# A change to a kernel

A Trainium2 kernel in raw Bass. Each change is traced through the code before it is run; then its result is given, and at the end why.

## The inputs

From the reference program:

~~~python
D_MODEL = 1024
BATCH = 1
SEQ = 256
DEPTH = 1
D_MIX = D_MODEL
HEAD_DIM = 64
SB_HEADS = 8
SB_WIDTH = SB_HEADS * HEAD_DIM
SG_HEADS = 8
SG_WIDTH = SG_HEADS * HEAD_DIM
D_IN = 3 * SB_WIDTH + 2 * SG_WIDTH
CHUNK = 128
Q_BLOCK = 128
N_GROUPS = 4
EXPERTS_PER_GROUP = 8
TOP_K = 2
D_EXPERT = 512
EPS = 1e-6
DA_HEADS = 4
DA_DIM = 64
NSA_HEADS = 8
NSA_GROUPS = 2
NSA_DIM = 64
NSA_CMP_BLOCK = 32
NSA_SEL_BLOCK = 64
NSA_TOPN = 16
NSA_WINDOW = 512
NSA_CMP_HIDDEN = 256
MEM_LEN = 256
CA_HEADS = 4
CA_DIM = 128
PEER_HEADS = 8
PEER_NKEYS = 128
PEER_EXPERTS = PEER_NKEYS * PEER_NKEYS
PEER_DKEY = 256
PEER_TOPK = 16
PEER_CHUNK = 128
DA_QK = DA_HEADS * 2 * DA_DIM
DA_V = DA_HEADS * 2 * DA_DIM
NSA_Q = NSA_HEADS * NSA_DIM
NSA_KV = 6 * NSA_GROUPS * NSA_DIM
NSA_G = NSA_HEADS * 3
IN_SIZES = (DA_QK, DA_QK, DA_V, NSA_Q, NSA_KV, NSA_G, D_MODEL, D_MODEL)
IN_TOTAL = DA_QK * 2 + DA_V + NSA_Q + NSA_KV + NSA_G + 2 * D_MODEL
_drawn_inputs = setup_inputs
def setup_inputs(seed=0):
    out = dict(first_inputs(seed))
    for name, value in second_inputs(seed + 1).items():
        if name != "x":
            out[name + "_2"] = value
    return out
def setup_inputs(seed=0):
    import zlib
    import numpy as np
    out = dict(_drawn_inputs(seed))
    spreads = {}
    factors = {'sg_norm_g': 4.612,
     'b_spatial': 3.265,
     'sb_out_norm_g': 3.105,
     'sg_out_norm_g': 3.976,
     'ffn_norm_g': 2.678,
     'b_router_group': 4.22,
     'b_router_expert': 4.327,
     'norm_mix_2': 4.17,
     'diff_subln_2': 5.756,
     'nsa_cmp_pos_2': 3.514,
     'nsa_ck_w1_2': 2.689,
     'nsa_ck_w2_2': 2.679,
     'norm_cross_2': 8.0,
     'norm_mem_2': 8.0,
     'norm_ffn_2': 45.961,
     'norm_final_2': 8.027}
    for name, (base, spread) in spreads.items():
        noise = np.random.default_rng([zlib.crc32(name.encode()), seed]).standard_normal(out[name].shape)
        drawn = base * np.exp(spread * noise) if base else spread * noise
        out[name] = __import__('jax').numpy.asarray(drawn.astype(out[name].dtype))
    for name, factor in factors.items():
        out[name] = (out[name] * factor).astype(out[name].dtype)
    return out
~~~

## The kernel

This version passes the check below. Parts that the changes do not touch are left out, as marked.

~~~python
from contextlib import ExitStack
import concourse.bass as bass
from concourse import mybir
F32 = mybir.dt.float32
F32R = mybir.dt.float32r
U32 = mybir.dt.uint32
ALU = mybir.AluOpType
ACT = mybir.ActivationFunctionType
AX = mybir.AxisListType.X
EPS = 1e-6
SLOTS = 64
LOWS_BEFORE_SUB = 45
TURN, TAKE = 50, 52
D = 1024
NC_CONST = dict(ident=128, tri=128, neg=128, m01=128, negu=128, neg1=128, one=128, dist=384, cmpb=128, cmpv=16,
                bd=512, esel=64, iota=128, sel=16, pst=16, plen=16)
NC_SMALL = dict(g_attn=8, g_mix=8, g_ffn=8, g_nmix=8, g_sub=1, g_cross=8, g_mem=8, g_peer=8, bsp=8, pos=32,
                lam=256, rb=36)
NC_ROWS = dict(sg=512, fin1=1024)
class Steps:
    def __init__(self, sem, names):
        self.sem, self.names, self.count = sem, list(names), 0
        self.value = {n: i + 1 for i, n in enumerate(self.names)}
        assert len(self.value) == len(self.names)
    def up(self, name):
        assert self.names[self.count] == name, (self.names[self.count], name)
        self.count += 1
        return self.sem, 1
    def at(self, name):
        return self.sem, self.value[name]
    def end(self):
        return self.sem, len(self.names)
class Own:
    def __init__(self, sem):
        self.sem, self.count = sem, 0
    def up(self):
        self.count += 1
        return self.sem, 1
    def at(self):
        return self.sem, self.count
class Bump:
    def __init__(self, t, lo, hi):
        self.t, self.at, self.hi = t, lo, hi
# ... lines 44 to 48 left out
def split_steps(u):
    return [f"{u}.{k}" for k in range(4)]
def program(nc, x, const, small, rows, w_in, w_sp, w_out, w_r, w_gate, w_up, w_down, mem, w_in2, ck1, ck2,
            w_a, w_b, w_out2, w_cq, w_ckv, w_co, w_pq, subk, peer_u, peer_v, fin2, out):
    with ExitStack() as ctx:
# ... lines 54 to 60 left out
        def sem(name):
            return ctx.enter_context(nc.semaphore(name))
        AR = sb("AR", [128, 8 * 4096])
        Wk = sb("Wk", [128, 9216])
        Hs = sb("Hs", [128, 2 * D])
        XSs = sb("XSs", [128, 2 * D])
        NTs = sb("NTs", [128, 8 * 256])
        CO = sb("CO", [128, sum(NC_CONST.values())])
        SM = sb("SM", [128, sum(NC_SMALL.values())])
        RW = sb("RW", [128, 2048])
        ST = sb("ST", [128, 64])
# ... lines 72 to 78 left out
                at += n
            return d
        co, sm, rw = parts(CO, NC_CONST), parts(SM, NC_SMALL), parts(RW, NC_ROWS)
        ident = co["ident"]
        H = Hs[:, :].rearrange("p (t d) -> p t d", t=2)
        XS = XSs[:, :].rearrange("p (t d) -> p t d", t=2)
        NT = NTs[:, :].rearrange("p (c t) -> p c t", c=8)
        WR = Wk[:, 8900:9188].rearrange("p (c n) -> p c n", c=8)
        HI = [rounded(f"HI{i}", "AR", (4 + i) * 4096, 4096) for i in range(2)]
        LO = [rounded(f"LO{i}", "AR", i * 4096, 4096) for i in range(4)]
        XHt, XLt = rounded("XH", "XSs", 0, 2048), rounded("XL", "NTs", 0, 2048)
        X2 = tuple(v[:, :].rearrange("p (c t) -> p c t", c=8) for v in (XHt, XLt))
# ... lines 91 to 99 left out
        ring = [sem(f"ring{i}") for i in range(7)]
        def piece(name, src, slot, half=None):
            ring_uses[slot] += 1
            loads[name] = (src, slot, half, (ring[slot], 16 * ring_uses[slot]))
        for n, (name, src) in enumerate((("in0", w_in[0]), ("in1", w_in[1]), ("in2", w_in[2]), ("in4", w_in[4]),
                                         ("in3", w_in[3]), ("out0", w_out[0]), ("out1", w_out[1]))):
# ... lines 106 to 110 left out
        for n, (name, src, half) in enumerate((
                ("b0", w_in2[0], 0), ("b1", w_in2[1], 1), ("b2", w_in2[2], 0), ("b3", w_in2[3], 1), ("b4", w_in2[4], 0),
                ("b5", w_in2[5], 1), ("ck0", ck1[0], None), ("ck1", ck1[1], None), ("b6", w_in2[6], 0), ("b7", w_in2[7], 1),
                ("b8", w_in2[8], 0), ("b9", w_in2[9], 1), ("wa", rows4(w_a), None), ("wb", rows4(w_b), None),
                ("kv0", w_ckv[0], 0), ("o20", w_out2[0], 1), ("o21", w_out2[1], 0), ("kv1", w_ckv[1], 1), ("cq", w_cq[0], 0),
                ("co", rows4(w_co), None), ("pq0", w_pq[0], 1), ("pq1", w_pq[1], 0), ("pq2", w_pq[2], 1), ("pq3", w_pq[3], 0))):
# ... lines 117 to 123 left out
        def load_piece(sp, name, behind=2):
# ... lines 125 to 127 left out
            src, dst = loads[name][0], raw(name)
            to = dst.rearrange("p (a n) -> p a n", a=src.shape[1]) if len(src.shape) == 3 else dst
            sp.dma_start(to, src).then_inc(*(arrived(name)[0], 16))
        def high_quarters(act, name, steps, quarters=range(4)):
            act.wait_ge(*arrived(name))
            w, hi = raw(name), HI[loads[name][2]][:, :]
            for k in quarters:
                cs = slice(1024 * k, 1024 * k + 1024)
                act.activation(hi[:, cs], w[:, cs], ACT.Copy).then_inc(*steps.up(f"{name}.{k}"))
        def low_quarters(eng, name, highs, steps, quarters=range(4)):
            w, hi, lo = raw(name), HI[loads[name][2]][:, :], LO[loads[name][1]][:, :]
            for k in quarters:
                cs = slice(1024 * k, 1024 * k + 1024)
                eng.wait_ge(*highs.at(f"{name}.{k}"))
                eng.tensor_tensor(lo[:, cs], w[:, cs], hi[:, cs].bitcast(F32), ALU.subtract).then_inc(*steps.up(f"{name}.{k}"))
# ... lines 143 to 152 left out
        def turned(pe, name, X, o, m, lows=None, xlows=None, tag=None):
# ... lines 154 to 162 left out
        def tokens(pe, name, X, o, tt, lows=None, xlows=None, tag=None, ncol=512):
            wh, wl = halves_of(name)
            xs = slice(tt * 128, tt * 128 + 128)
            for c in range(8):
# ... lines 167 to 170 left out
                t = three(pe, o, X[0][:, c, xs], X[1][:, c, xs], wh[:, c, 0:ncol], wl[:, c, 0:ncol], c == 0, c == 7)
            return t
        def matvec(pe, o, lhs, rhs, n):
# ... lines 174 to 189 stand in the diff
            for c in range(8):
                if c % 2 == 0:
                    dve.wait_ge(*highs.at(f"{tag}{c + 1}"))
                dve.scalar_tensor_tensor(X[1][:, c, :], chunk(c), 1.0 if gain is None else gain[:, c:c + 1],
                                         X[0][:, c, :].bitcast(F32), ALU.mult, ALU.subtract).then_inc(*steps.up(f"{tag}{c}"))
        def mean(dve, ss, width):
# ... lines 196 to 198 left out
        def square_sum_dve(dve, src, junk, ss):
            return dve.tensor_tensor_reduce(junk, src, src, 1.0, 0.0, ALU.mult, ALU.add, ss)
        def scaled(dve, o, i, s):
            return dve.tensor_scalar(o, i, s, None, ALU.mult)
        own, a_own = Own(sem("dve_own")), Own(sem("act_own"))
        eights = lambda tag: [f"{tag}{c}" for c in range(8)]
# ... lines 205 to 217 stand in the diff
                                     "r00", "r01", "r10", "r11"])
        a_pool = Steps(sem("a_pool"), ["ws"])
        wk = Bump(Wk, 0, 9200)
        w2 = Bump(AR, 6 * 4096, 8 * 4096)
# ... lines 222 to 224 left out
        MX = wk(2048, "p (t n) -> p t n", t=2)
# ... lines 226 to 230 left out
        def mixers_sp(sp):
# ... lines 232 to 242 left out
            sp.wait_ge(*a_pe.at("q3"))
            load_piece(sp, "in3")
            sp.wait_ge(*a_pe.at("k3"))
            load_piece(sp, "out0")
            sp.wait_ge(*a_pe.at("v1"))
            load_piece(sp, "out1")
        def mixers_pe(pe):
# ... lines 250 to 256 stand in the diff
                turned(pe, "in0", X2, P(m % 2)[:, 0:256], m, *((a_dve, a_dve, "x") if m == 0 else ())).then_inc(*a_pe.up(f"q{m}"))
            for m in range(4):
                if m >= 2:
                    pe.wait_ge(*a_act.at(f"k{m - 2}"))
                turned(pe, "in1", X2, P(2 + m % 2)[:, 0:256], m, *((a_dve,) if m == 0 else ())).then_inc(*a_pe.up(f"k{m}"))
            pe.wait_ge(*a_act.at("k3"))
            for b, (kt, qt) in enumerate(blocks):
# ... lines 264 to 267 left out
                t.then_inc(*a_pe.up(f"z{b}"))
# ... lines 269 to 287 left out
            t.then_inc(*a_pe.up("space"))
            A = T1.rearrange("p (b h t) -> p b h t", b=3, h=8)
            pe.wait_ge(*a_act.at("e2"))
            for h in range(8):
                i = h % 2 * 4 + h // 2
                cs = slice(h * 64, h * 64 + 64)
                mm(pe, P(0)[:, cs], A[:, 0, i, :], AV[:, 0, cs], True, True)
                mm(pe, P(1)[:, cs], A[:, 1, i, :], AV[:, 0, cs], True, False)
# ... lines 296 to 302 stand in the diff
                           *((a_dve, "m") if j + tt == 0 else ())).then_inc(*a_pe.up(f"r{j}{tt}"))
        def mixers_act(act):
            act.wait_ge(ld_x, 16)
            square_sum(act, H[:, 0, :], XS[:, 0, :], ST[:, 0:1]).then_inc(*a_act.up("sq"))
            act.wait_ge(*a_dve.at("mean"))
            act.activation(ST[:, 0:2], ST[:, 0:2], ACT.Sqrt).then_inc(*a_act.up("root"))
# ... lines 309 to 317 stand in the diff
                act.activation(aq[:, m, :], P(m % 2)[:, 0:256], ACT.Copy, scale=0.125).then_inc(*a_act.up(f"q{m}"))
            high_quarters(act, "in2", a_act)
            for m in range(4):
                act.wait_ge(*a_pe.at(f"k{m}"))
                act.activation(ak[:, m, :], P(2 + m % 2)[:, 0:256], ACT.Copy, scale=1.0).then_inc(*a_act.up(f"k{m}"))
            high_quarters(act, "in4", a_act)
            for b in range(3):
                act.wait_ge(*a_pe.at(f"z{b}"))
# ... lines 326 to 354 left out
            for b in range(3):
                l = T1[:, b * 1024:(b + 1) * 1024]
                if b == 1:
                    act.wait_ge(*a_pe.at("sum1"))
# ... lines 359 to 363 left out
            for tt in range(2):
                act.wait_ge(*a_pe.at("pv"))
                square_sum(act, P(tt), SPL[:, 1024 * tt:1024 * tt + 512], ST[:, 8 + tt:9 + tt])
                act.wait_ge(*a_dve.at("mx1u"))
                t = square_sum(act, MX[:, tt, 512:1024], SPL[:, 1024 * tt + 512:1024 * tt + 1024], ST[:, 10 + tt:11 + tt])
# ... lines 369 to 376 stand in the diff
            dve.wait_ge(*a_act.at("sq"))
            dve.wait_ge(*a_dve.at("ss"))
            mean(dve, ST[:, 0:2], D).then_inc(*a_dve.up("mean"))
            dve.wait_ge(*a_act.at("root"))
            dve.reciprocal(ST[:, 0:2], ST[:, 0:2]).then_inc(*a_dve.up("rstd"))
# ... lines 382 to 389 stand in the diff
                s = SPL[:, b * 1024:(b + 1) * 1024]
                dve.wait_ge(*a_act.at(f"ln{b}"))
                dve.scalar_tensor_tensor(s, P(2 * b, 2), 0.0, T1[:, b * 1024:(b + 1) * 1024], ALU.max, ALU.add).then_inc(
# ... lines 393 to 400 left out
            mean(dve, ST[:, 4:6], 512).then_inc(*a_dve.up("meanv"))
# ... lines 402 to 513 left out
        def experts_pe(pe):
# ... lines 515 to 537 left out
            def add(ex):
# ... lines 539 to 627 left out
        def route_dve(dve):
            steps = {
# ... lines 630 to 822 left out
        def first_end_dve(dve):
            dve.wait_ge(*m_dve.at("r11"))
            square_sum_dve(dve, H[:, 1, :], XS[:, 1, :], ST[:, 1:2]).then_inc(*m_dve.up("ss2"))
            dve.wait_ge(*m_act.at("sq2"))
            dve.wait_ge(*m_dve.at("ss2"))
            mean(dve, ST[:, 0:2], D).then_inc(*m_dve.up("mean2"))
# ... lines 829 to 831 left out
            for tt in range(2):
                t = dve.scalar_tensor_tensor(H[:, tt, :], H[:, tt, :], ST[:, tt:tt + 1], rw["fin1"], ALU.mult, ALU.mult)
            t.then_inc(*m_dve.up("normed"))
        def weighted(k):
# ... lines 836 to 842 stand in the diff
        b_dve_names = [*split_steps("b0"), "ss", "mean", "rstd", "xs1", *eights("x"), *split_steps("b1"), "lam0", "lam1",
                       *split_steps("b2"), *split_steps("b3"), *split_steps("b4"), *split_steps("b5")]
        pe_pieces = {2: "cmp", 4: "sel", 5: "key", 7: "spread", 9: "score", 14: "turnc", 16: "cmpv"}
# ... lines 846 to 848 left out
        for n in range(27):
# ... lines 850 to 862 left out
            for half in range(2):
# ... lines 864 to 872 left out
                if half == 0:
                    b_act_names += {11: ["osq0"], 12: ["osq1"], 13: ["oroot"]}.get(n, [])
                    b_dve_names += {13: ["omean", "orstd"], 14: ["oa"], 16: ["oat"]}.get(n, [])
# ... lines 876 to 882 stand in the diff
        b_dve_names += ["ssm", "meanm", *split_steps("b7"), "rstdm", "mem", *split_steps("b8"), *split_steps("b9")]
        b_dve_names += [*branch(0, ("sa", "sb", "sx")), *split_steps("kv0"), *eights("m"), *branch(1, ("sa", "sb", "sx")),
                        *split_steps("o20")]
        b_pe, b_act, b_dve = Steps(sem("b_pe"), b_pe_names), Steps(sem("b_act"), b_act_names), Steps(sem("b_dve"), b_dve_names)
        b_pool = Steps(sem("b_pool"), ["kp"])
        ld_c2 = sem("ld_c2")
# ... lines 889 to 912 left out
        SGA = w2(2048, "p (t n) -> p t n", t=2)
        SGB = w2(2048, "p (t n) -> p t n", t=2)
# ... lines 915 to 917 left out
        MM = RW[:, :].rearrange("p (t d) -> p t d", t=2)
        MX2 = tuple(rounded(n, "AR", at, 2048)[:, :].rearrange("p (c t) -> p c t", c=8)
# ... lines 920 to 939 left out
        def turn_bank(m):
            return 2 + (m // 2 if m < 8 else m) % 2
# ... lines 942 to 948 stand in the diff
                turned(pe, "b0", X2, P(m % 2)[:, 0:256], m, *((b_dve, b_dve, "x") if m == 0 else ())).then_inc(*b_pe.up(f"q{m}"))
            for m in range(4):
                if m >= 2:
                    pe.wait_ge(*b_act.at(f"k{m - 2}"))
                turned(pe, "b1", X2, P(2 + m % 2)[:, 0:256], m, *((b_dve,) if m == 0 else ())).then_inc(*b_pe.up(f"k{m}"))
            for tt in range(2):
                tokens(pe, "b2", X2, P(4 + tt), tt, *((b_dve,) if tt == 0 else ())).then_inc(*b_pe.up(f"va{tt}"))
            for name, tag, bank, before in (("b3", "qb", 0, "q"), ("b4", "kv", 2, "k")):
                for m in range(4):
                    pe.wait_ge(*b_act.at(f"{tag}{m - 2}" if m >= 2 else f"{before}{m + 2}"))
                    turned(pe, name, X2, P(bank + m % 2)[:, 0:256], m, *((b_dve,) if m == 0 else ())).then_inc(*b_pe.up(f"{tag}{m}"))
            for tt in range(2):
                tokens(pe, "b5", X2, P(6 + tt)[:, 0:280], tt, *((b_dve,) if tt == 0 else ()), ncol=280).then_inc(*b_pe.up(f"vb{tt}"))
# ... lines 962 to 1011 left out
            def values(n):
                p = PT[:, n % 4, :]
                pe.wait_ge(*b_act.at(f"pt{n}"))
                if n < 8:
                    cs = slice(n // 2 * 128, n // 2 * 128 + 128)
# ... lines 1017 to 1070 left out
            for tt in range(2):
                for j in range(2):
                    cs = slice(j * 512, j * 512 + 512)
                    if tt:
                        pe.wait_ge(*b_dve.at(f"sb0{j}"))
                    for o, w, bank, v in ((OAT, "wa", 4, "a"), (OBT, "wb", 6, "b")):
                        ws = raw(w).rearrange("p (c n) -> p c n", c=4)
                        matvec(pe, P(bank + j), lambda c: o[:, c, tt * 128:tt * 128 + 128], lambda c: ws[:, c, cs], 4).then_inc(
                            *b_pe.up(f"{v}{tt}{j}"))
# ... lines 1080 to 1086 stand in the diff
            square_sum(act, H[:, 0, :], XS[:, 0, :], ST[:, 0:1]).then_inc(*b_act.up("sq"))
            act.wait_ge(*b_dve.at("mean"))
# ... lines 1089 to 1096 stand in the diff
                for m in range(4):
                    act.wait_ge(*b_pe.at(f"{tag}{m}"))
                    act.activation(dst[:, m, :], P(bank + m % 2)[:, 0:256], ACT.Copy, scale=scale).then_inc(*b_act.up(f"{tag}{m}"))
# ... lines 1100 to 1103 left out
            for tt in range(2):
                act.wait_ge(*b_pe.at(f"va{tt}"))
                act.activation(VA[:, tt, :], P(4 + tt), ACT.Copy).then_inc(*b_act.up(f"va{tt}"))
# ... lines 1107 to 1166 left out
            square_sum(act, MM[:, 0, :], junk[:, 0, :], ST[:, 24:25]).then_inc(*b_act.up("sqm"))
            for j in range(4):
# ... lines 1169 to 1174 left out
                    act.activation(ST[:, 24:26], ST[:, 24:26], ACT.Sqrt).then_inc(*b_act.up("rootm"))
                for tt in range(2):
                    act.wait_ge(*b_pe.at(f"g{j}{tt}"))
# ... lines 1178 to 1185 stand in the diff
            square_sum_dve(dve, H[:, 1, :], XS[:, 1, :], ST[:, 1:2]).then_inc(*b_dve.up("ss"))
            dve.wait_ge(*b_act.at("sq"))
            dve.wait_ge(*b_dve.at("ss"))
            mean(dve, ST[:, 0:2], D).then_inc(*b_dve.up("mean"))
            dve.wait_ge(*b_act.at("root"))
            dve.reciprocal(ST[:, 0:2], ST[:, 0:2]).then_inc(*b_dve.up("rstd"))
            dve.wait_ge(*b_dve.at("rstd"))
            scaled(dve, XS[:, 1, :], H[:, 1, :], ST[:, 1:2]).then_inc(*b_dve.up("xs1"))
            turn_dve(dve, X2, sm["g_nmix"], b_act, b_dve, "x")
            low_quarters(dve, "b1", b_act, b_dve)
            lam = sm["lam"]
            for i in range(2):
                t = dve.tensor_tensor_reduce(S4[:, i, 0:64], lam[:, 128 * i:128 * i + 64], lam[:, 128 * i + 64:128 * i + 128], 1.0, 0.0,
                                             ALU.mult, ALU.add, lm[:, i:i + 1])
                t.then_inc(*b_dve.up(f"lam{i}"))
            dve.wait_ge(*b_act.at("lam"))
            dve.tensor_scalar(lm[:, 4:5], lm[:, 3:4], lm[:, 2:3], -0.2, ALU.subtract, ALU.add).then_inc(*own.up())
# ... lines 1203 to 1323 left out
            def branches(tt):
                for j in range(2):
                    cs = slice(j * 512, j * 512 + 512)
                    dve.wait_ge(*b_pe.at(f"a{tt}{j}"))
                    dve.tensor_tensor(SGA[:, tt, cs], SGA[:, tt, cs], P(4 + j), ALU.mult).then_inc(*b_dve.up(f"sa{tt}{j}"))
                    dve.wait_ge(*b_pe.at(f"b{tt}{j}"))
                    dve.tensor_tensor(SGB[:, tt, cs], SGB[:, tt, cs], P(6 + j), ALU.mult).then_inc(*b_dve.up(f"sb{tt}{j}"))
                    dve.wait_ge(*b_dve.at(f"sb{tt}{j}"))
                    dve.tensor_tensor(XS[:, tt, cs], SGA[:, tt, cs], SGB[:, tt, cs], ALU.add).then_inc(*b_dve.up(f"sx{tt}{j}"))
            branches(0)
            low_quarters(dve, "kv0", b_act, b_dve)
            turn_dve(dve, MX2, sm["g_mem"], b_act, b_dve, "m")
            branches(1)
            low_quarters(dve, "o20", b_act, b_dve)
# ... lines 1338 to 1344 stand in the diff
                                     "o0", "o1", *split_steps("pq0"), *split_steps("pq1")])
        c_dve = Steps(sem("c_dve"), [*eights("x"), *split_steps("o21"), "r00", "r01", *split_steps("kv1"),
                                     "r10", "r11", "ssz", "meanz", "rstdz", "zs", *split_steps("cq"), *eights("z"),
                                     "max", "negmax", "den", "soft", *split_steps("pq0"), *split_steps("pq1"),
# ... lines 1349 to 1364 left out
        def cross_pe(pe):
            for m in range(4):
                if m >= 2:
                    pe.wait_ge(*c_act.at(f"k{m - 2}"))
# ... lines 1369 to 1375 stand in the diff
                           *((c_dve, "x") if j + tt == 0 else ())).then_inc(*c_pe.up(f"r{j}{tt}"))
            for tt in range(2):
# ... lines 1378 to 1384 stand in the diff
            pe.wait_ge(*c_act.at("q3"))
            for tt in range(2):
                for h in range(4):
                    t = mm(pe, P(2 * tt + h // 2)[:, (h % 2) * 256:(h % 2) * 256 + 256], cqT[:, h, tt * 128:tt * 128 + 128],
                           ckT[:, h, :], True, True)
            t.then_inc(*c_pe.up("score"))
# ... lines 1391 to 1399 left out
            for h in range(4):
# ... lines 1401 to 1403 left out
                if h % 2:
                    t.then_inc(*c_pe.up(f"o{h // 2}"))
            pe.wait_ge(*c_act.at("o1"))
            pe.wait_ge(*arrived("co"))
            wo = raw("co").rearrange("p (c n) -> p c n", c=4)
            for j in range(2):
                for tt in range(2):
                    matvec(pe, P(2 + 2 * j + tt), lambda c: OT[:, c, tt * 128:tt * 128 + 128],
                           lambda c: wo[:, c, j * 512:j * 512 + 512], 4).then_inc(*c_pe.up(f"w{j}{tt}"))
        def cross_act(act):
# ... lines 1414 to 1421 stand in the diff
            act.wait_ge(*c_dve.at("r11"))
            square_sum(act, H[:, 0, :], XS[:, 0, :], ST[:, 0:1]).then_inc(*c_act.up("sqz"))
            act.wait_ge(*c_dve.at("meanz"))
            act.activation(ST[:, 0:2], ST[:, 0:2], ACT.Sqrt).then_inc(*c_act.up("rootz"))
            high_quarters(act, "cq", c_act)
# ... lines 1427 to 1434 stand in the diff
            act.wait_ge(*c_dve.at("negmax"))
            for a in range(8):
                t = act.activation(CS4[:, a // 4, a % 4, :], P(a // 2)[:, (a % 2) * 256:(a % 2) * 256 + 256], ACT.Exp,
                                   bias=cmx[:, a:a + 1], scale=csc, accum_out=cden[:, a:a + 1])
            t.then_inc(*c_act.up("soft"))
            for m in range(2):
                for pair in range(2):
                    act.wait_ge(*c_pe.at(f"turnp{2 * m + pair}"))
                    act.activation(CPT[:, m, 2 * pair:2 * pair + 2, :], P(4 + 2 * m + pair).rearrange("p (h t) -> p h t", h=2),
                                   ACT.Copy).then_inc(*c_act.up(f"pt{2 * m + pair}"))
            for i in range(2):
                act.wait_ge(*c_pe.at(f"o{i}"))
# ... lines 1447 to 1449 left out
        def cross_dve(dve):
            turn_dve(dve, X2, None, c_act, c_dve, "x")
            def residual(j):
                for tt in range(2):
                    h = H[:, tt, j * 512:(j + 1) * 512]
                    dve.wait_ge(*c_pe.at(f"r{j}{tt}"))
                    dve.tensor_tensor(h, P(4 + 2 * j + tt), h, ALU.add).then_inc(*c_dve.up(f"r{j}{tt}"))
# ... lines 1457 to 1460 left out
            dve.wait_ge(*c_dve.at("r11"))
            square_sum_dve(dve, H[:, 1, :], XS[:, 1, :], ST[:, 1:2]).then_inc(*c_dve.up("ssz"))
            dve.wait_ge(*c_act.at("sqz"))
            dve.wait_ge(*c_dve.at("ssz"))
            mean(dve, ST[:, 0:2], D).then_inc(*c_dve.up("meanz"))
            dve.wait_ge(*c_act.at("rootz"))
            dve.reciprocal(ST[:, 0:2], ST[:, 0:2]).then_inc(*c_dve.up("rstdz"))
            dve.wait_ge(*c_dve.at("rstdz"))
            for tt in range(2):
                t = scaled(dve, XS[:, tt, :], H[:, tt, :], ST[:, tt:tt + 1])
            t.then_inc(*c_dve.up("zs"))
            low_quarters(dve, "cq", c_act, c_dve)
            turn_dve(dve, X2, sm["g_cross"], c_act, c_dve, "z")
            dve.wait_ge(*c_pe.at("score"))
            dve.tensor_reduce(cmx, P(0, 4).rearrange("p (a n) -> p a n", n=256), AX, ALU.max).then_inc(*c_dve.up("max"))
            dve.wait_ge(*c_dve.at("max"))
            scaled(dve, cmx, cmx, -csc).then_inc(*c_dve.up("negmax"))
            dve.wait_ge(*c_act.at("soft"))
# ... lines 1479 to 1484 left out
            low_quarters(dve, "pq0", c_act, c_dve)
            low_quarters(dve, "pq1", c_act, c_dve)
            for j in range(2):
                for tt in range(2):
# ... lines 1489 to 1495 stand in the diff
            for m in range(4):
                hc = 4 * ui + m
                p_pe_names.append(f"q{hc}")
                p_act_names.append(f"q{hc}")
# ... lines 1500 to 1504 left out
        p_pe = Steps(sem("p_pe"), [*p_pe_names, "t0", "t1", "t2"])
        p_act = Steps(sem("p_act"), [*p_act_names, "exp", "t0", "t1", "t2"])
        p_dve = Steps(sem("p_dve"), ["ss", "mean", "rstd", "xs1", *eights("x"), "ga0", "gc0", "ga1", "gc1", "ga2", "gc2", "sub", "gates"])
# ... lines 1508 to 1531 left out
        S = w2(4096, "p (a n) -> p a n", a=32)
# ... lines 1533 to 1542 left out
        def peer_sp(sp):
            for name, step in (("pq2", c_pe.at("q3")), ("pq3", c_pe.at("w11"))):
                sp.wait_ge(*step)
                load_piece(sp, name)
# ... lines 1547 to 1553 stand in the diff
                if hc >= 4:
                    pe.wait_ge(*p_act.at(f"key{hc - 4}"))
                for tt in range(2):
                    t = mm(pe, P(b)[:, tt * 128:tt * 128 + 128], QP[:, m, tt * 128:tt * 128 + 128], SKS[hc // 8][:, hc % 8, :], True, True)
                t.then_inc(*p_pe.up(f"key{hc}"))
            for ui in range(4):
                lows = c_dve if ui < 2 else p_pool
                for m in range(4):
                    hc = 4 * ui + m
                    if hc >= 4:
                        pe.wait_ge(*p_act.at(f"q{hc - 4}"))
# ... lines 1565 to 1571 left out
        def pairs_turned_pe(pe):
            pe.wait_ge(*p_dve.at("gates"))
            bg = BG.rearrange("p (t h) k -> p t (h k)", t=2)
            for n, src in enumerate((II[:, 0], II[:, 1], bg)):
                for tt in range(2):
                    t = tr(pe, P(n)[:, tt * 128:tt * 128 + 128], src[:, tt, :])
                t.then_inc(*p_pe.up(f"t{n}"))
        def peer_act(act):
            act.wait_ge(*c_dve.at("w11"))
            for k in range(2):
                act.dma_start(SKS[k], subk.rearrange("p (a n) -> p a n", a=16)[:, 8 * k:8 * k + 8, :]).then_inc(ld_sk, 16)
            square_sum(act, H[:, 0, :], XS[:, 0, :], ST[:, 0:1]).then_inc(*p_act.up("sq"))
            act.wait_ge(*p_dve.at("mean"))
# ... lines 1585 to 1592 stand in the diff
                act.activation(v, P(4 + hc % 4)[:, 0:256].rearrange("p (t n) -> p t n", t=2), ACT.Copy).then_inc(*p_act.up(f"key{hc}"))
            for ui in range(4):
                if 1 <= ui < 3:
                    high_quarters(act, f"pq{ui + 1}", p_act)
                for m in range(4):
                    hc = 4 * ui + m
                    act.wait_ge(*p_pe.at(f"q{hc}"))
                    if hc >= 4:
                        act.wait_ge(*p_pe.at(f"key{hc - 4}"))
                    act.activation(QP[:, m, :], P(hc % 4)[:, 0:256], ACT.Copy).then_inc(*p_act.up(f"q{hc}"))
# ... lines 1603 to 1681 left out
        def peer_dve(dve):
            dve.wait_ge(*c_dve.at("w11"))
            square_sum_dve(dve, H[:, 1, :], XS[:, 1, :], ST[:, 1:2]).then_inc(*p_dve.up("ss"))
            dve.wait_ge(*p_act.at("sq"))
            dve.wait_ge(*p_dve.at("ss"))
            mean(dve, ST[:, 0:2], D).then_inc(*p_dve.up("mean"))
            dve.wait_ge(*p_act.at("root"))
            dve.reciprocal(ST[:, 0:2], ST[:, 0:2]).then_inc(*p_dve.up("rstd"))
            dve.wait_ge(*p_dve.at("rstd"))
            scaled(dve, XS[:, 1, :], H[:, 1, :], ST[:, 1:2]).then_inc(*p_dve.up("xs1"))
            turn_dve(dve, X2, sm["g_peer"], p_act, p_dve, "x")
            for ui in range(4):
                between = low if ui >= 2 else nothing
                for half in range(2):
                    dve.wait_ge(*p_act.at(f"key{4 * ui + (2 * half + 1 if ui else 3)}"))
                    top16(dve, S, TS, TIi, [tt * 16 + 4 * ui + m for tt in range(2) for m in (2 * half, 2 * half + 1)], between)
# ... lines 1698 to 1807 left out
        def dense_pe(pe):
            def up(i):
                o = P(4 + i % 4)[:, 0:256]
                pe.wait_ge(t_low, i + 1)
                if i < 4:
                    pe.wait_ge(*p_act.at(f"key{12 + i}"))
                else:
                    pe.wait_ge(gelu_done, i - 3)
                for c in range(8):
                    cs = slice(c * 128, c * 128 + 128)
                    t = three(pe, o, TH[:, i % 3, cs], TL[:, i % 5, cs], XH[:, c, :], XL[:, c, :], c == 0, c == 7)
                t.then_inc(did, 1)
# ... lines 1820 to 2012 left out
def layout(i):
# ... lines 2014 to 2019 left out
    small = dict(g_attn=pc(f["attn_norm_g"][0]),
                 g_mix=pc(np.concatenate([f["sb_out_norm_g"][0], f["sg_out_norm_g"][0]])),
                 g_ffn=pc(f["ffn_norm_g"][0]), g_nmix=pc(f["norm_mix_2"][0]), g_sub=pc(f["diff_subln_2"][0]),
                 g_cross=pc(f["norm_cross_2"][0]), g_mem=pc(f["norm_mem_2"][0]), g_peer=pc(f["norm_ffn_2"][0]),
# ... lines 2024 to 2030 left out
    qa, ka, va, qb, kv, gb, ga, gbb = np.split(w2, np.cumsum([512, 512, 512, 512, 768, 24, 1024]), axis=1)
    qb = qb.reshape(1024, 2, 4, 64).transpose(0, 2, 1, 3).reshape(1024, 512)
    kv = kv.reshape(1024, 6, 2, 64)
# ... lines 2034 to 2068 left out
~~~

## The check

Each version is built for the chip and then run in the instruction-level simulator with its race detector on. The run must end, and the outputs must be finite and agree with the reference within bounds. A version can fail by a data race, a semaphore race, a deadlock, NaN or inf, wrong values, a read of memory that it has not written, or a refusal by the build. The simulator fills memory that was never written with NaN and refuses most reads of bytes that still belong to an earlier tile.

## Change 1, to the kernel above

~~~diff
--- before.py
+++ after.py
@@ -174,16 +174,19 @@
             for c in range(n):
                 t = mm(pe, o, lhs(c), rhs(c), c == 0, c == n - 1)
             return t
-        def turn_pe(pe, src):
+        def turn_pe(pe, src, steps, name):
             for c in range(8):
                 for tt in range(2):
                     o = P(c // 2)[:, (c % 2) * 256 + tt * 128:(c % 2) * 256 + tt * 128 + 128]
                     t = tr(pe, o, src[:, tt, c::8])
-            return t
+                if c % 2:
+                    t.then_inc(*steps.up(f"{name}.{c // 2}"))
         def chunk(c):
             return P(c // 2)[:, (c % 2) * 256:(c % 2) * 256 + 256]
-        def turn_act(act, X, gain, steps, tag):
+        def turn_act(act, X, gain, steps, tag, turned, name):
             for c in range(8):
+                if c % 2 == 0:
+                    act.wait_ge(*turned.at(f"{name}.{c // 2}"))
                 act.activation(X[0][:, c, :], chunk(c), ACT.Copy, scale=1.0 if gain is None else gain[:, c:c + 1]).then_inc(
                     *steps.up(f"{tag}{c}"))
         def turn_dve(dve, X, gain, highs, steps, tag):
@@ -205,13 +208,13 @@
         fours = lambda tag: [f"{tag}{m}" for m in range(4)]
         twos = lambda tag: [f"{tag}{t}" for t in range(2)]
         ld_x, ld_id, ld_sm, ld_co, ld_rw, ld_wr, ld_ws = (sem(f"ld_{n}") for n in ("x", "id", "sm", "co", "rw", "wr", "ws"))
-        a_pe = Steps(sem("a_pe"), ["turn", *fours("q"), *fours("k"), "z0", "z1", "z2", *twos("v"), *twos("g"), *twos("u"),
-                                   "sum0", "sum1", "sum2", "space", "pv", "turn2", "r00", "r01", "r10", "r11"])
-        a_act = Steps(sem("a_act"), ["sq", "root", "xs0", *eights("x"), *split_steps("in0"), *split_steps("in1"), *fours("q"),
+        a_pe = Steps(sem("a_pe"), [*split_steps("turn"), *fours("q"), *fours("k"), "z0", "z1", "z2", *twos("v"), *twos("g"), *twos("u"),
+                                   "sum0", "sum1", "sum2", "space", "pv", *split_steps("turn2"), "r00", "r01", "r10", "r11"])
+        a_act = Steps(sem("a_act"), ["sq", "root", "xs0", "in0.0", "in0.1", "in0.2", *eights("x"), "in0.3", *split_steps("in1"), *fours("q"),
                                      *split_steps("in2"), *fours("k"), *split_steps("in4"), "abs", "exp", "ln0", "ln1", "ln2",
                                      *twos("v"), *split_steps("in3"), *twos("g"), "sqv", *split_steps("out0"), *twos("u"), "rootv",
                                      "e0", "e1", "e2", *split_steps("out1"), "sqm", "rootm", *eights("m")])
-        a_dve = Steps(sem("a_dve"), ["ss", "mean", "rstd", "xs1", *eights("x"), *split_steps("in0"), *split_steps("in1"),
+        a_dve = Steps(sem("a_dve"), ["ss", "mean", "rstd", "xs1", "in0.0", "in0.1", *eights("x"), "in0.2", "in0.3", *split_steps("in1"),
                                      *split_steps("in2"), *split_steps("in4"), "sp0", "sp0m", "sp1", "sp2", "sp2m",
                                      *split_steps("in3"), *split_steps("out0"), "meanv", "rstdv", "vg", "min0", "min2",
                                      "mx0", "mx0u", "mx1", "mx1u", *split_steps("out1"), "meanm", "rstdm", "ms", *eights("m"),
@@ -250,7 +253,7 @@
             pe.wait_ge(ld_id, 16)
             pe.wait_ge(*a_act.at("xs0"))
             pe.wait_ge(*a_dve.at("xs1"))
-            turn_pe(pe, XS).then_inc(*a_pe.up("turn"))
+            turn_pe(pe, XS, a_pe, "turn")
             for m in range(4):
                 if m >= 2:
                     pe.wait_ge(*a_act.at(f"q{m - 2}"))
@@ -296,7 +299,7 @@
                 t = mm(pe, P(1)[:, cs], A[:, 2, i, :], AV[:, 1, cs], False, True)
             t.then_inc(*a_pe.up("pv"))
             pe.wait_ge(*a_dve.at("ms"))
-            turn_pe(pe, MX).then_inc(*a_pe.up("turn2"))
+            turn_pe(pe, MX, a_pe, "turn2")
             for j in range(2):
                 for tt in range(2):
                     tokens(pe, f"out{j}", X2, P(4 + 2 * j + tt), tt, *((a_dve,) if tt == 0 else ()),
@@ -309,9 +312,9 @@
             act.wait_ge(*a_dve.at("rstd"))
             act.activation(XS[:, 0, :], H[:, 0, :], ACT.Copy, scale=ST[:, 0:1]).then_inc(*a_act.up("xs0"))
             act.wait_ge(ld_sm, 16)
-            act.wait_ge(*a_pe.at("turn"))
-            turn_act(act, X2, sm["g_attn"], a_act, "x")
-            high_quarters(act, "in0", a_act)
+            high_quarters(act, "in0", a_act, range(3))
+            turn_act(act, X2, sm["g_attn"], a_act, "x", a_pe, "turn")
+            high_quarters(act, "in0", a_act, range(3, 4))
             high_quarters(act, "in1", a_act)
             for m in range(4):
                 act.wait_ge(*a_pe.at(f"q{m}"))
@@ -369,8 +372,7 @@
             t.then_inc(*a_act.up("sqm"))
             act.wait_ge(*a_dve.at("meanm"))
             act.activation(ST[:, 8:12], ST[:, 8:12], ACT.Sqrt).then_inc(*a_act.up("rootm"))
-            act.wait_ge(*a_pe.at("turn2"))
-            turn_act(act, X2, sm["g_mix"], a_act, "m")
+            turn_act(act, X2, sm["g_mix"], a_act, "m", a_pe, "turn2")
         def mixers_dve(dve):
             dve.wait_ge(ld_x, 16)
             square_sum_dve(dve, H[:, 1, :], XS[:, 1, :], ST[:, 1:2]).then_inc(*a_dve.up("ss"))
@@ -382,8 +384,10 @@
             dve.wait_ge(*a_dve.at("rstd"))
             scaled(dve, XS[:, 1, :], H[:, 1, :], ST[:, 1:2]).then_inc(*a_dve.up("xs1"))
             dve.wait_ge(ld_sm, 16)
+            low_quarters(dve, "in0", a_act, a_dve, range(2))
             turn_dve(dve, X2, sm["g_attn"], a_act, a_dve, "x")
-            for name in ("in0", "in1", "in2", "in4"):
+            low_quarters(dve, "in0", a_act, a_dve, range(2, 4))
+            for name in ("in1", "in2", "in4"):
                 low_quarters(dve, name, a_act, a_dve)
             dve.wait_ge(ld_co, 16)
             for b, (kt, qt) in enumerate(blocks):
@@ -836,7 +840,7 @@
             if 0 <= k < 8:
                 return k - 1 if k % 2 else None
             return k if 8 <= k < 24 else None
-        b_pe_names = ["turn", *fours("q"), *fours("k"), *twos("va"), *fours("qb"), *fours("kv"), *twos("vb")]
+        b_pe_names = [*split_steps("turn"), *fours("q"), *fours("k"), *twos("va"), *fours("qb"), *fours("kv"), *twos("vb")]
         b_act_names = [*split_steps("b0"), *split_steps("b1"), "sq", "root", "xs0", *eights("x"), "lam", *fours("q"), *split_steps("b2"),
                        *fours("k"), *split_steps("b3"), *twos("va"), *split_steps("b4"), *fours("qb"), *split_steps("b5"), *fours("kv"),
                        *twos("vb"), "gt"]
@@ -876,7 +880,7 @@
                     b_pe_names += {15: ["oturn"]}.get(n, [])
         b_pe_names += [f"g{j}{tt}" for j in range(4) for tt in range(2)]
         branch = lambda tt, vs: [f"{v}{tt}{j}" for j in range(2) for v in vs]
-        b_pe_names += [*branch(0, "ab"), "turnm", *branch(1, "ab")]
+        b_pe_names += [*branch(0, "ab"), *split_steps("turnm"), *branch(1, "ab")]
         b_act_names += ["ob", "sqm"]
         b_act_names += [*split_steps("b7"), "rootm", *twos("g0"), *split_steps("b8"), *twos("g1"), *split_steps("b9"), *twos("g2"),
                         *twos("g3"), *split_steps("kv0"), *eights("m"), *split_steps("o20")]
@@ -942,7 +946,7 @@
         def mixers2_pe(pe):
             pe.wait_ge(*b_act.at("xs0"))
             pe.wait_ge(*b_dve.at("xs1"))
-            turn_pe(pe, XS).then_inc(*b_pe.up("turn"))
+            turn_pe(pe, XS, b_pe, "turn")
             for m in range(4):
                 if m >= 2:
                     pe.wait_ge(*b_act.at(f"q{m - 2}"))
@@ -1080,7 +1084,7 @@
                 if tt == 0:
                     pe.wait_ge(*b_dve.at("mem"))
                     pe.wait_ge(*b_act.at("g31"))
-                    turn_pe(pe, MM).then_inc(*b_pe.up("turnm"))
+                    turn_pe(pe, MM, b_pe, "turnm")
         def mixers2_act(act):
             act.wait_ge(*m_dve.at("normed"))
             act.dma_start(CK2, ck2.rearrange("p (b h n) -> p b h n", b=2, h=2)).then_inc(ld_c2, 16)
@@ -1089,8 +1093,7 @@
             act.activation(ST[:, 0:2], ST[:, 0:2], ACT.Sqrt).then_inc(*b_act.up("root"))
             act.wait_ge(*b_dve.at("rstd"))
             act.activation(XS[:, 0, :], H[:, 0, :], ACT.Copy, scale=ST[:, 0:1]).then_inc(*b_act.up("xs0"))
-            act.wait_ge(*b_pe.at("turn"))
-            turn_act(act, X2, sm["g_nmix"], b_act, "x")
+            turn_act(act, X2, sm["g_nmix"], b_act, "x", b_pe, "turn")
             act.wait_ge(*b_dve.at("lam1"))
             act.activation(lm[:, 2:4], lm[:, 0:2], ACT.Exp).then_inc(*b_act.up("lam"))
             def evac(dst, tag, bank, scale=1.0):
@@ -1178,8 +1181,7 @@
                     act.activation((SGA, SGB)[j // 2][:, tt, (j % 2) * 512:(j % 2) * 512 + 512], P(2 * (j % 2) + tt),
                                    ACT.Sigmoid).then_inc(*b_act.up(f"g{j}{tt}"))
             high_quarters(act, "kv0", b_act)
-            act.wait_ge(*b_pe.at("turnm"))
-            turn_act(act, MX2, sm["g_mem"], b_act, "m")
+            turn_act(act, MX2, sm["g_mem"], b_act, "m", b_pe, "turnm")
             high_quarters(act, "o20", b_act)
         def mixers2_dve(dve):
             dve.wait_ge(*m_dve.at("normed"))
@@ -1338,7 +1340,7 @@
         def mixers2_pool(pool):
             pool.wait_ge(*b_act.at("kv3"))
             pool.memset(KP[:, 16:32, :], 0.0).then_inc(*b_pool.up("kp"))
-        c_pe = Steps(sem("c_pe"), [*fours("k"), "turnx", "r00", "r01", "r10", "r11", *twos("v"), "turnz", *fours("q"), "score",
+        c_pe = Steps(sem("c_pe"), [*fours("k"), *split_steps("turnx"), "r00", "r01", "r10", "r11", *twos("v"), *split_steps("turnz"), *fours("q"), "score",
                                    *fours("turnp"), "o0", "o1", "w00", "w01", "w10", "w11"])
         c_act = Steps(sem("c_act"), [*fours("k"), *eights("x"), *split_steps("o21"), *split_steps("kv1"), "sqz", "rootz",
                                      *split_steps("cq"), *twos("v"), *eights("z"), *fours("q"), "soft", *fours("pt"),
@@ -1369,7 +1371,7 @@
                 turned(pe, "kv0", MX2, P(m % 2)[:, 0:256], m, *((b_dve, b_dve, "m") if m == 0 else ())).then_inc(*c_pe.up(f"k{m}"))
             pe.wait_ge(*b_dve.at("sx11"))
             pe.wait_ge(*c_act.at("k3"))
-            turn_pe(pe, XS).then_inc(*c_pe.up("turnx"))
+            turn_pe(pe, XS, c_pe, "turnx")
             for j, lows in ((0, b_dve), (1, c_dve)):
                 for tt in range(2):
                     tokens(pe, f"o2{j}", X2, P(4 + 2 * j + tt), tt, *((lows,) if tt == 0 else ()),
@@ -1378,7 +1380,7 @@
                 tokens(pe, "kv1", MX2, P(tt), tt, *((c_dve,) if tt == 0 else ())).then_inc(*c_pe.up(f"v{tt}"))
             pe.wait_ge(*c_dve.at("zs"))
             pe.wait_ge(*c_act.at("v1"))
-            turn_pe(pe, XS).then_inc(*c_pe.up("turnz"))
+            turn_pe(pe, XS, c_pe, "turnz")
             for m in range(4):
                 pe.wait_ge(*(c_act.at(f"q{m - 2}") if m >= 2 else c_dve.at("r11")))
                 turned(pe, "cq", X2, P(4 + m % 2)[:, 0:256], m, *((c_dve, c_dve, "z") if m == 0 else ())).then_inc(*c_pe.up(f"q{m}"))
@@ -1414,8 +1416,7 @@
             for m in range(4):
                 act.wait_ge(*c_pe.at(f"k{m}"))
                 act.activation(ckT[:, m, :], P(m % 2)[:, 0:256], ACT.Copy, scale=1.0).then_inc(*c_act.up(f"k{m}"))
-            act.wait_ge(*c_pe.at("turnx"))
-            turn_act(act, X2, None, c_act, "x")
+            turn_act(act, X2, None, c_act, "x", c_pe, "turnx")
             high_quarters(act, "o21", c_act)
             act.wait_ge(*c_pe.at("r01"))
             high_quarters(act, "kv1", c_act)
@@ -1427,8 +1428,7 @@
             for tt in range(2):
                 act.wait_ge(*c_pe.at(f"v{tt}"))
                 act.activation(CV[:, tt, :], P(tt), ACT.Copy).then_inc(*c_act.up(f"v{tt}"))
-            act.wait_ge(*c_pe.at("turnz"))
-            turn_act(act, X2, sm["g_cross"], c_act, "z")
+            turn_act(act, X2, sm["g_cross"], c_act, "z", c_pe, "turnz")
             for m in range(4):
                 act.wait_ge(*c_pe.at(f"q{m}"))
                 act.activation(cqT[:, m, :], P(4 + m % 2)[:, 0:256], ACT.Copy, scale=1.0).then_inc(*c_act.up(f"q{m}"))
@@ -1489,7 +1489,7 @@
                     h = H[:, tt, j * 512:(j + 1) * 512]
                     dve.wait_ge(*c_pe.at(f"w{j}{tt}"))
                     dve.tensor_tensor(h, P(2 + 2 * j + tt), h, ALU.add).then_inc(*c_dve.up(f"w{j}{tt}"))
-        p_pe_names, p_act_names = ["turn"], ["sq", "root", "xs0", *eights("x")]
+        p_pe_names, p_act_names = [*split_steps("turn")], ["sq", "root", "xs0", *eights("x")]
         for ui in range(4):
             if 1 <= ui < 3:
                 p_act_names += split_steps(f"pq{ui + 1}")
@@ -1547,7 +1547,7 @@
         def peer_pe(pe):
             pe.wait_ge(*p_act.at("xs0"))
             pe.wait_ge(*p_dve.at("xs1"))
-            turn_pe(pe, XS).then_inc(*p_pe.up("turn"))
+            turn_pe(pe, XS, p_pe, "turn")
             def keys(hc):
                 m, b = hc % 4, 4 + hc % 4
                 pe.wait_ge(*p_act.at(f"q{hc}"))
@@ -1585,8 +1585,7 @@
             act.activation(ST[:, 0:2], ST[:, 0:2], ACT.Sqrt).then_inc(*p_act.up("root"))
             act.wait_ge(*p_dve.at("rstd"))
             act.activation(XS[:, 0, :], H[:, 0, :], ACT.Copy, scale=ST[:, 0:1]).then_inc(*p_act.up("xs0"))
-            act.wait_ge(*p_pe.at("turn"))
-            turn_act(act, X2, sm["g_peer"], p_act, "x")
+            turn_act(act, X2, sm["g_peer"], p_act, "x", p_pe, "turn")
             def keys(hc):
                 v = S.rearrange("p (t a) n -> p t a n", t=2)[:, :, hc, :]
                 act.wait_ge(*p_pe.at(f"key{hc}"))
~~~

### Trace

1. The hunks, in diff order.
 - `turn_pe` takes `steps, name` and increments after each odd `c`. It returns nothing. It writes PSUM banks 0 to 3 and reads `src`.
 - `turn_act` waits at `f"{name}.{c // 2}"` before each even `c`. It reads banks 0 to 3 and writes `X[0]`.
 - `a_pe`, `a_act`, `a_dve` name lists: "turn" and "turn2" become four steps each; in0 quarters move around the x steps.
 - `mixers_pe`: two `turn_pe` calls, on `XS` and on `MX`.
 - `mixers_act`: in0 quarters 0 to 2 go before the turn, quarter 3 after; the waits on "turn" and "turn2" go.
 - `mixers_dve`: in0 quarters 0 and 1 go before `turn_dve`, 2 and 3 after.
 - `b_pe_names`, `mixers2_pe`, `mixers2_act`: "turn" on `XS`, "turnm" on `MM`.
 - `c_pe`, `cross_pe`, `cross_act`: "turnx" and "turnz" on `XS`.
 - `p_pe_names`, `peer_pe`, `peer_act`: "turn" on `XS`.

2. Do the names agree with the order of the increments? `split_steps("turn")` gives turn.0 to turn.3. `turn_pe` increments at c = 1, 3, 5, 7, hence names .0, .1, .2, .3. On ACT the emission is sq, root, xs0, in0.0, in0.1, in0.2, x0 to x7, in0.3, in1, which equals the list. On DVE it is ss, mean, rstd, xs1, in0.0, in0.1, x0 to x7, in0.2, in0.3, in1, in2, in4, also equal. The assertion in `Steps.up` holds on these lines, and the callers no longer chain `.then_inc` on the missing return value.

3. Can the new order in the first mixer deadlock? ACT waits for in0's arrival, then does three quarters, then waits for turn.0. PE's turn needs `xs0` and `xs1`, both issued before the in0 quarters on their engines. DVE's in0.0 and in0.1 need ACT's in0.0 and in0.1, which precede the turn. DVE's x0 needs ACT's x1, which needs turn.0. PE needs nothing from in0 for the turn. No cycle shows in the printed lines. The start of the in0 load stands in left-out lines of `mixers_sp`.

4. Is the PSUM side covered? At c = 0 and c = 1, with tt = 0 and 1, PE writes P(0) columns 0 to 511, four transposes, and the fourth carries turn.0. The Trainium skill's TensorE page states that matmuls start and complete in program order, so turn.0 at value 1 means all of bank 0 is written. ACT then reads chunks 0 and 1 from bank 0 while PE writes bank 1. At c = 6, 7 the bank is 3 and the step turn.3. A reader and writer are in different banks at each trip, so no bank conflict comes from the split.

5. Does q0 write P(0) while DVE still reads chunk 1 there? Formerly in0.0 followed x7 on DVE; now it precedes x0. The waits inside `turned` are left out. The passing second mixer already has the b0 quarters before x0 in `b_dve_names` and calls `turned(pe, "b0", X2, P(m % 2)..., (b_dve, b_dve, "x"))` onto the same P(0), so whatever that function waits on with tag "x" serves this order of low quarters as well. This suspicion finds no support in printed lines.

6. Does the early in0 work on ACT and DVE touch memory still in use? `HI` views lie in AR slots 4 and 5 and `LO` views in slots 0 to 3. Neither is XSs or NTs. Each low quarter waits on its own high: `eng.wait_ge(*highs.at(f"{name}.{k}"))`. Nothing there meets the transposes.

7. What does `turn_act` write, and does PE still read it? The destination is `X2`, and
 `XHt, XLt = rounded("XH", "XSs", 0, 2048), rounded("XL", "NTs", 0, 2048)`
 makes `X2[0]` a view of XSs from element 0, 2048 wide. The source of the transposes is
 `XS = XSs[:, :].rearrange("p (t d) -> p t d", t=2)`.
 These are the same 2048 elements per partition.
 - First trip: PE finishes c = 0, 1 and turn.0 fires. ACT passes `act.wait_ge(*turned.at("turn.0"))` and writes `X2[0][:, 0, :]`, elements 0 to 255 of XSs, then chunk 1, elements 256 to 511.
 - PE meanwhile goes on with c = 2: `src[:, 0, 2::8]` reads elements 2, 10, ..., 1018, and tt = 1 reads 1026, ..., 2042. Elements 2, 10, ..., 250 lie in ACT's range 0 to 255.
 - Middle trip: after turn.1 ACT writes chunk 2, elements 512 to 767, while PE at c = 4 reads 4, 12, ..., 1020, overlapping at 516 to 764.
 - Last trip: after turn.3 all reads are complete, so chunks 6 and 7 are safe.
 Before the change `act.wait_ge(*a_pe.at("turn"))` stood in front of every write and covered all sixteen transposes. That wait has gone, and turn.0 says nothing about c = 2 to 7.

8. Does another wait order them? Between `turn.0` and the write of chunk 0 ACT has no further wait. The three in0 quarters precede it in time in the first mixer, but ACT's own work does not order PE; the engines run apart and meet only at semaphores, as the Trainium skill's architecture page says. The write-after-read pairs stay unordered.

9. The other calls. `turn_pe(pe, MX, a_pe, "turn2")` reads Wk through `MX`, so XH is clear of it. "turnm" reads `MM`, which is RW, and writes `MX2` in AR, clear as well. `mixers2_act` "turn", `cross_act` "turnx" and "turnz" and `peer_act` "turn" all read `XS` and write `X2`, the same overlap, and there no filler work delays ACT. At those sites PE may transpose overwritten values, so wrong numbers could follow too.

10. Weighing. The name lists, PSUM banks and cycles give nothing. The missing order between PE reads of XSs at c ≥ 2 and ACT writes of chunks 0 to 5 exists on every schedule, beginning with the first turn. The forecast is a data race in SBUF, reported before any comparison of values.

Verdict before the run: it fails with a data race (chance of passing: 4 in 100).

### Result

The version failed with a data race.

~~~text
RaceCondition: Single-core race (core 0)
WRITE(XH_55) without proper synchronization with prior op READ(XSs) which is PE instruction #5, but this WRITE is only synchronized with PE instructions through #4.
Prior Instruction I-1808 :  PE Matmult out=[dt.float32@PS_set+512:[[4096, 128], [1, 128]]] in=[dt.float32@CO_set:[[2176, 128], [1, 128]], dt.float32@XSs_set+2:[[2048, 128], [8, 128]]] start_tensor_calc=True stop_tensor_calc=True is_transpose=True tile_size=(128, 128) tile_position=(0, 0) 
Current Instruction I-14797 : ACT Activation wait:S[a_pe]>=1 out=[dt.float32r@XH_55_set:[[2048, 128], [1, 256]]] in=[dt.float32@PS_set:[[4096, 128], [1, 256]], 0, dt.float32@SM_set:[[389, 128], [1, 1]], 0] func=ActivationFunctionType.Copy  update:S[a_act]++1
~~~

## Why change 1 failed

Another version passed the same check. Against the failing version:

~~~diff
--- before.py
+++ after.py
@@ -82,6 +82,7 @@
         ident = co["ident"]
         H = Hs[:, :].rearrange("p (t d) -> p t d", t=2)
         XS = XSs[:, :].rearrange("p (t d) -> p t d", t=2)
+        XZ = AR[:, 7 * 4096:7 * 4096 + 2048].rearrange("p (t d) -> p t d", t=2)
         NT = NTs[:, :].rearrange("p (c t) -> p c t", c=8)
         WR = Wk[:, 8900:9188].rearrange("p (c n) -> p c n", c=8)
         HI = [rounded(f"HI{i}", "AR", (4 + i) * 4096, 4096) for i in range(2)]
@@ -253,7 +254,7 @@
             pe.wait_ge(ld_id, 16)
             pe.wait_ge(*a_act.at("xs0"))
             pe.wait_ge(*a_dve.at("xs1"))
-            turn_pe(pe, XS, a_pe, "turn")
+            turn_pe(pe, XZ, a_pe, "turn")
             for m in range(4):
                 if m >= 2:
                     pe.wait_ge(*a_act.at(f"q{m - 2}"))
@@ -310,7 +311,7 @@
             act.wait_ge(*a_dve.at("mean"))
             act.activation(ST[:, 0:2], ST[:, 0:2], ACT.Sqrt).then_inc(*a_act.up("root"))
             act.wait_ge(*a_dve.at("rstd"))
-            act.activation(XS[:, 0, :], H[:, 0, :], ACT.Copy, scale=ST[:, 0:1]).then_inc(*a_act.up("xs0"))
+            act.activation(XZ[:, 0, :], H[:, 0, :], ACT.Copy, scale=ST[:, 0:1]).then_inc(*a_act.up("xs0"))
             act.wait_ge(ld_sm, 16)
             high_quarters(act, "in0", a_act, range(3))
             turn_act(act, X2, sm["g_attn"], a_act, "x", a_pe, "turn")
@@ -382,7 +383,7 @@
             dve.wait_ge(*a_act.at("root"))
             dve.reciprocal(ST[:, 0:2], ST[:, 0:2]).then_inc(*a_dve.up("rstd"))
             dve.wait_ge(*a_dve.at("rstd"))
-            scaled(dve, XS[:, 1, :], H[:, 1, :], ST[:, 1:2]).then_inc(*a_dve.up("xs1"))
+            scaled(dve, XZ[:, 1, :], H[:, 1, :], ST[:, 1:2]).then_inc(*a_dve.up("xs1"))
             dve.wait_ge(ld_sm, 16)
             low_quarters(dve, "in0", a_act, a_dve, range(2))
             turn_dve(dve, X2, sm["g_attn"], a_act, a_dve, "x")
@@ -946,7 +947,7 @@
         def mixers2_pe(pe):
             pe.wait_ge(*b_act.at("xs0"))
             pe.wait_ge(*b_dve.at("xs1"))
-            turn_pe(pe, XS, b_pe, "turn")
+            turn_pe(pe, XZ, b_pe, "turn")
             for m in range(4):
                 if m >= 2:
                     pe.wait_ge(*b_act.at(f"q{m - 2}"))
@@ -1092,7 +1093,7 @@
             act.wait_ge(*b_dve.at("mean"))
             act.activation(ST[:, 0:2], ST[:, 0:2], ACT.Sqrt).then_inc(*b_act.up("root"))
             act.wait_ge(*b_dve.at("rstd"))
-            act.activation(XS[:, 0, :], H[:, 0, :], ACT.Copy, scale=ST[:, 0:1]).then_inc(*b_act.up("xs0"))
+            act.activation(XZ[:, 0, :], H[:, 0, :], ACT.Copy, scale=ST[:, 0:1]).then_inc(*b_act.up("xs0"))
             turn_act(act, X2, sm["g_nmix"], b_act, "x", b_pe, "turn")
             act.wait_ge(*b_dve.at("lam1"))
             act.activation(lm[:, 2:4], lm[:, 0:2], ACT.Exp).then_inc(*b_act.up("lam"))
@@ -1192,7 +1193,7 @@
             dve.wait_ge(*b_act.at("root"))
             dve.reciprocal(ST[:, 0:2], ST[:, 0:2]).then_inc(*b_dve.up("rstd"))
             dve.wait_ge(*b_dve.at("rstd"))
-            scaled(dve, XS[:, 1, :], H[:, 1, :], ST[:, 1:2]).then_inc(*b_dve.up("xs1"))
+            scaled(dve, XZ[:, 1, :], H[:, 1, :], ST[:, 1:2]).then_inc(*b_dve.up("xs1"))
             turn_dve(dve, X2, sm["g_nmix"], b_act, b_dve, "x")
             low_quarters(dve, "b1", b_act, b_dve)
             lam = sm["lam"]
@@ -1331,7 +1332,7 @@
                     dve.wait_ge(*b_pe.at(f"b{tt}{j}"))
                     dve.tensor_tensor(SGB[:, tt, cs], SGB[:, tt, cs], P(6 + j), ALU.mult).then_inc(*b_dve.up(f"sb{tt}{j}"))
                     dve.wait_ge(*b_dve.at(f"sb{tt}{j}"))
-                    dve.tensor_tensor(XS[:, tt, cs], SGA[:, tt, cs], SGB[:, tt, cs], ALU.add).then_inc(*b_dve.up(f"sx{tt}{j}"))
+                    dve.tensor_tensor(SGA[:, tt, cs], SGA[:, tt, cs], SGB[:, tt, cs], ALU.add).then_inc(*b_dve.up(f"sx{tt}{j}"))
             branches(0)
             low_quarters(dve, "kv0", b_act, b_dve)
             turn_dve(dve, MX2, sm["g_mem"], b_act, b_dve, "m")
@@ -1371,7 +1372,7 @@
                 turned(pe, "kv0", MX2, P(m % 2)[:, 0:256], m, *((b_dve, b_dve, "m") if m == 0 else ())).then_inc(*c_pe.up(f"k{m}"))
             pe.wait_ge(*b_dve.at("sx11"))
             pe.wait_ge(*c_act.at("k3"))
-            turn_pe(pe, XS, c_pe, "turnx")
+            turn_pe(pe, SGA, c_pe, "turnx")
             for j, lows in ((0, b_dve), (1, c_dve)):
                 for tt in range(2):
                     tokens(pe, f"o2{j}", X2, P(4 + 2 * j + tt), tt, *((lows,) if tt == 0 else ()),
@@ -1380,7 +1381,7 @@
                 tokens(pe, "kv1", MX2, P(tt), tt, *((c_dve,) if tt == 0 else ())).then_inc(*c_pe.up(f"v{tt}"))
             pe.wait_ge(*c_dve.at("zs"))
             pe.wait_ge(*c_act.at("v1"))
-            turn_pe(pe, XS, c_pe, "turnz")
+            turn_pe(pe, XZ, c_pe, "turnz")
             for m in range(4):
                 pe.wait_ge(*(c_act.at(f"q{m - 2}") if m >= 2 else c_dve.at("r11")))
                 turned(pe, "cq", X2, P(4 + m % 2)[:, 0:256], m, *((c_dve, c_dve, "z") if m == 0 else ())).then_inc(*c_pe.up(f"q{m}"))
@@ -1467,7 +1468,7 @@
             dve.reciprocal(ST[:, 0:2], ST[:, 0:2]).then_inc(*c_dve.up("rstdz"))
             dve.wait_ge(*c_dve.at("rstdz"))
             for tt in range(2):
-                t = scaled(dve, XS[:, tt, :], H[:, tt, :], ST[:, tt:tt + 1])
+                t = scaled(dve, XZ[:, tt, :], H[:, tt, :], ST[:, tt:tt + 1])
             t.then_inc(*c_dve.up("zs"))
             low_quarters(dve, "cq", c_act, c_dve)
             turn_dve(dve, X2, sm["g_cross"], c_act, c_dve, "z")
@@ -1547,7 +1548,7 @@
         def peer_pe(pe):
             pe.wait_ge(*p_act.at("xs0"))
             pe.wait_ge(*p_dve.at("xs1"))
-            turn_pe(pe, XS, p_pe, "turn")
+            turn_pe(pe, XZ, p_pe, "turn")
             def keys(hc):
                 m, b = hc % 4, 4 + hc % 4
                 pe.wait_ge(*p_act.at(f"q{hc}"))
@@ -1584,7 +1585,7 @@
             act.wait_ge(*p_dve.at("mean"))
             act.activation(ST[:, 0:2], ST[:, 0:2], ACT.Sqrt).then_inc(*p_act.up("root"))
             act.wait_ge(*p_dve.at("rstd"))
-            act.activation(XS[:, 0, :], H[:, 0, :], ACT.Copy, scale=ST[:, 0:1]).then_inc(*p_act.up("xs0"))
+            act.activation(XZ[:, 0, :], H[:, 0, :], ACT.Copy, scale=ST[:, 0:1]).then_inc(*p_act.up("xs0"))
             turn_act(act, X2, sm["g_peer"], p_act, "x", p_pe, "turn")
             def keys(hc):
                 v = S.rearrange("p (t a) n -> p t a n", t=2)[:, :, hc, :]
@@ -1687,7 +1688,7 @@
             dve.wait_ge(*p_act.at("root"))
             dve.reciprocal(ST[:, 0:2], ST[:, 0:2]).then_inc(*p_dve.up("rstd"))
             dve.wait_ge(*p_dve.at("rstd"))
-            scaled(dve, XS[:, 1, :], H[:, 1, :], ST[:, 1:2]).then_inc(*p_dve.up("xs1"))
+            scaled(dve, XZ[:, 1, :], H[:, 1, :], ST[:, 1:2]).then_inc(*p_dve.up("xs1"))
             turn_dve(dve, X2, sm["g_peer"], p_act, p_dve, "x")
             for ui in range(4):
                 between = low if ui >= 2 else nothing
~~~

The rule is in the code and the message; no skill page is needed for it. `XHt` is `rounded("XH", "XSs", 0, 2048)`, so `X2[0]` and `XS` are the same 2048 elements of `XSs`.

The removed `act.wait_ge(*a_pe.at("turn"))` followed an increment on the last of sixteen transposes; that protected the passing kernel. Now `turn.0` (S[a_pe]>=1) rides on the fourth transpose, the end of c = 1. ACT then writes chunk 0, elements 0 to 255. The fifth transpose, c = 2 and tt = 0, reads `XSs_set+2` in steps of 8 (2, 10, ..., 1018) and writes `PS_set+512`, bank 1. Hence PE instruction #5 against "only synchronized ... through #4".

The repair puts the source in `XZ`, slot 7 of `AR`, written by `xs0` and `xs1` and read by `turn_pe`; the second mixer and the peer turn do the same, turnz reads `XZ` as written by `zs`, and turnx reads `SGA`. Source and `XH` no longer overlap, so it cures the fault and keeps the early start.

A chip would be exposed too: the architecture page calls unsynchronised concurrent access a real hazard, and ACT overwrites inputs of pending transposes. In the first mixer the in0 quarters may let PE finish first; not run.

The trace in hindsight. The forecast was right. Step 7 decided it: its element ranges (2 to 1018, 0 to 255, 516 to 764) recount correctly, and the message names its first pair, the c = 2 read and the chunk 0 write. 

Step 3 left the start of the in0 load open and step 5 leaned on the left-out `turned`. The passing version keeps the moved in0 quarters and the four-step turns, so the simulator settles both doubts. The overlaps in step 9 at the second mixer, turnx, turnz and the peer turn were not reported before the run stopped; the passing version has none of them.

To carry over. When one wait on a finished loop is split into per-part waits, check whether the consumer's output shares memory with the producer's source that later parts still read. The increment for a part covers only the reads issued up to it.
